# A change to a kernel

A Trainium2 kernel in raw Bass. Each change is traced through the code before it is run; then its result is given, and at the end why.

## The inputs

From the reference program:

~~~python
D_MODEL = 2048
BATCH = 1
SEQ = 256
DEPTH = 1
GRID_W = 64
D_ATTN = D_MODEL // 2
HEAD_DIM = 128
N_ATTN_HEADS = D_ATTN // HEAD_DIM
WIN_R = 8
WIN_C = 16
D_REC = D_MODEL - D_ATTN
REC_BLOCKS = 8
REC_BLOCK_W = D_REC // REC_BLOCKS
CONV_W = 4
C_RG = 8.0
D_IN_PROJ = 3 * D_ATTN + 2 * D_REC
D_FF = -(-8 * D_MODEL // (3 * 256)) * 256
D_PLE = 256
EPS = 1e-6
NEG_INF = -1e9
A_HEADS = D_MODEL // (2 * HEAD_DIM)
A_WIDTH = A_HEADS * HEAD_DIM
DILATED_PAIRS = ((128, 1), (512, 4), (2048, 16))
BLK = 128
ROPE_THETA = 500000.0
A_ROT_DIM = HEAD_DIM // 4
B_HEADS = D_MODEL // (2 * HEAD_DIM)
MLA_Q_RANK = D_MODEL // 4
MLA_KV_RANK = D_MODEL // 4
MLA_NOPE = 128
MLA_ROPE = 64
MLA_V = 128
B_WIDTH = B_HEADS * MLA_V
MIX_WIDTH = A_WIDTH + B_WIDTH
IN_SPLITS = [A_WIDTH, 2 * A_WIDTH, 3 * A_WIDTH, 3 * A_WIDTH + MLA_Q_RANK,
             3 * A_WIDTH + MLA_Q_RANK + MLA_KV_RANK]
IN_COLS = 3 * A_WIDTH + MLA_Q_RANK + MLA_KV_RANK + MLA_ROPE
PEER_HEADS = 8
PEER_N_KEYS = 128
def setup_inputs(seed=0):
    out = dict(first_inputs(seed))
    for name, value in second_inputs(seed + 1).items():
        if name != "x":
            out[name + "_2"] = value
    return out
def setup_inputs(seed=0):
    import zlib
    import numpy as np
    out = dict(_drawn_inputs(seed))
    spreads = {}
    factors = {'b_rg_a': 8.0, 'b_rg_i': 6.383, 'g_ple_pre': 3.607}
    for name, (base, spread) in spreads.items():
        noise = np.random.default_rng([zlib.crc32(name.encode()), seed]).standard_normal(out[name].shape)
        drawn = base * np.exp(spread * noise) if base else spread * noise
        out[name] = __import__('jax').numpy.asarray(drawn.astype(out[name].dtype))
    for name, factor in factors.items():
        out[name] = (out[name] * factor).astype(out[name].dtype)
    return out
~~~

## The kernel

This version passes the check below. Parts that the changes do not touch are left out, as marked.

~~~python
from contextlib import ExitStack, contextmanager
import numpy as np
import concourse.bass as bass
from concourse import mybir
ALU = mybir.AluOpType
ACT = mybir.ActivationFunctionType
AXX = mybir.AxisListType.X
F32 = mybir.dt.float32
F32R = mybir.dt.float32r
I32 = mybir.dt.int32
U32 = mybir.dt.uint32
P = 128
S = 256
T = S // P
D = 2048
KD = D // P
# ... lines 17 to 19 left out
GRID_W, ROWS = 64, S // 64
WIN_R, WIN_C = 8, 16
# ... lines 22 to 24 left out
KF = FF // P
# ... lines 26 to 29 left out
KL = LAT // P
# ... lines 31 to 35 left out
RAW = 4
PARTS = 4
# ... lines 38 to 41 left out
BAND = 512
CH = 2048
SLOTS = 8
DOWN = KF
# ... lines 46 to 48 left out
ADA_EARLY = 1
ADA_DOWN = ADA_EARLY + KF // 4
ADA_FFN = ADA_DOWN + 7
# ... lines 52 to 61 left out
def down_ada_ends(g):
    return next(m for m in range(DOWN) if (g - ADA_DOWN + 1) * KD <= down_ada(m).stop)
# ... lines 64 to 72 left out
N_IN = 40
N_WOUT = 16
# ... lines 75 to 91 left out
def build_program(nc, io):
    PLAN, N_CHUNKS = stream_plan()
    with ExitStack() as ctx:
# ... lines 95 to 101 left out
        def sem(name):
            if name not in sems:
                sems[name] = ctx.enter_context(nc.semaphore(name))
            return sems[name]
# ... lines 106 to 130 left out
        bank = [ctx.enter_context(nc.psum_tensor(f"bank{i}", [P, BAND], F32)) for i in range(8)]
# ... lines 132 to 193 left out
        def beside(name, over, lo_over, lo_first):
            gap = (place[lo_over] - place[over]) // 4 + lo_first
            both = rounded(name, over, 0, gap + KD * S)
            hi = both[:, 0:KD * S].rearrange("p (k s) -> p k s", k=KD)
            lo = both[:, gap:gap + KD * S].rearrange("p (k s) -> p k s", k=KD)
            def pair(k):
                at = both[:, k * S:(k + 1) * S]
                return bass.AP(tensor=at.tensor, offset=at.offset, ap=[list(at.ap[0]), [gap, 2], [1, S]])
            return hi, lo, pair
        h3_hi, h3_lo, h3_pair = beside("h3_both", "xT", "aux", 0)
        ffn_raw = [ring[:, i * CH:(i + 1) * CH] for i in range(RAW)]
        ffn_hi = [rounded(f"ffn_hi{i}", "ring", (RAW + i) * CH, CH)[:, :] for i in range(PARTS)]
        raw_lo = [rounded(f"raw_lo{i}", "ring", i * CH, CH)[:, :] for i in range(RAW)]
# ... lines 207 to 228 left out
        h2_hi, h2_lo, h2_pair = beside("h2_both", "xT", "big", 6144)
        raw, part_hi = ffn_raw, ffn_hi
        part_lo = [rounded(f"part_lo{n}", "nat" if n < 2 else "big", (n % 2) * CH, CH)[:, :] for n in range(PARTS)]
# ... lines 232 to 243 left out
        multiplied = sem("multiplied")
# ... lines 245 to 263 left out
        SPLIT_GU = N_IN + N_WOUT
# ... lines 265 to 267 left out
        SPLIT_PQ, SPLIT_EXP = SPLIT_P2 + P2_N, SPLIT_P2 + P2_N + 16
# ... lines 269 to 272 left out
        def wait_multiplied(eng, phase, j, it=0, per=0):
            eng.wait_ge(multiplied, PLAN[phase]["chunk"] + j + 1 + per * it)
        def out_no(phase, o):
            return PLAN[phase]["out"] + o
        def out_bank(phase, o):
            return bank[out_no(phase, o) % 4]
        def down_bank(o):
            return bank[out_no("down", o) % 4 + (4 if o < 4 else 0)]
        def ada_bank(g):
            return bank[0 if isinstance(g, int) and ADA_DOWN - 1 <= g < ADA_DOWN + 3 else 4]
        def wait_bank(pe, phase, o, it=0, per=0):
            n = out_no(phase, o) - 3
            if n > 0:
                pe.wait_ge(taken, n + per * it)
        def loop(eng, n):
            return eng.Fori(0, n)
        class Steps:
# ... lines 290 to 301 left out
            def loop(self, n, per):
                with self.eng.Fori(0, n) as it:
                    start, self.off = self.n, it * per
                    yield it
                    assert self.n == start + per, (self.n - start, per)
                self.off = 0
                self.n = start + n * per
# ... lines 309 to 315 left out
        def gain(name, first=0):
# ... lines 317 to 319 left out
            return ap.rearrange("p (r c) -> p r c", c=GRID_W)
        def split_products(out, hi, lo, x_hi, x_lo, start, stop):
            nc.tensor.matmul(out, hi, x_hi, start=start, stop=False)
            nc.tensor.matmul(out, hi, x_lo, start=False, stop=False)
            return nc.tensor.matmul(out, lo, x_hi, start=False, stop=stop)
# ... lines 325 to 330 stand in the diff
        def halves(ps):
            return ps[:, 0:2 * S].rearrange("p (a s) -> p s a", a=2)
        def wait_lo(eng, n):
# ... lines 334 to 351 stand in the diff
        def moving_chunk(n, out, lhs_hi, lhs_lo, first, last, halves=range(T), between=None, each=None):
            for k in range(4):
                if each:
                    each(k)
                if k == 2 and between:
                    between()
                ks = slice(k * BAND, (k + 1) * BAND)
                for t in halves:
                    m = split_products(out(t)[:, :], lhs_hi(k, t), lhs_lo(k, t), ffn_hi[n % PARTS][:, ks],
                                       raw_lo[n % RAW][:, ks], first and k == 0, last and k == 3)
            return m
        def moving_high_first(pe, n, out, lhs_hi, lhs_lo, first, last, halves=range(T), each=None):
            for k in range(4):
                if each:
                    each(k)
                for t in halves:
                    nc.tensor.matmul(out(t)[:, :], lhs_hi(k, t), ffn_hi[n % PARTS][:, k * BAND:(k + 1) * BAND],
                                     start=first and k == 0, stop=False)
                    nc.tensor.matmul(out(t)[:, :], lhs_lo(k, t), ffn_hi[n % PARTS][:, k * BAND:(k + 1) * BAND],
                                     start=False, stop=False)
            wait_lo(pe, n)
            for k in range(4):
                for t in halves:
                    m = nc.tensor.matmul(out(t)[:, :], lhs_hi(k, t), raw_lo[n % RAW][:, k * BAND:(k + 1) * BAND],
# ... lines 376 to 482 left out
        class PacedACT:
# ... lines 484 to 506 left out
            def out(self, h):
# ... lines 508 to 510 left out
                a.activation(self.hi[:, h, :], ps, ACT.Copy, scale=self.gain_of(h)).then_inc(sem(f"{kind}_hi"), 1)
# ... lines 512 to 514 left out
        TURN_AT = {"n1": 0, "h3": KD, "n4": 2 * KD, "n5": 3 * KD, "n6": 4 * KD, "h2": 4 * KD + 2 * KL}
        def split_turn_hi(a, name, n, hi, scale):
            for k in range(n):
                a.wait_ge(sem("x_turned"), TURN_AT[name] + k + 1)
                a.activation(hi[:, k, :], bank[4 + k % 4][:, 0:S], ACT.Copy, scale=scale(k)).then_inc(
                    sem("x_hi_out"), 1)
        def mod_hi(a, steps, name, k, hi):
            ps = bank[4 + k % 4][:, 0:S]
            a.wait_ge(sem("x_turned"), TURN_AT[name] + k + 1)
            if k % 2:
                if k >= 2:
                    a.wait_ge(sem("x_lo_out"), TURN_AT[name] + k - 1)
# ... lines 527 to 531 left out
        def mod_lo(v, steps, name, k, hi, lo):
            v.wait_ge(sem("x_hi_out"), TURN_AT[name] + k + 1)
            if k % 2 == 0:
                if k >= 2:
                    v.wait_ge(sem("x_lo_out"), TURN_AT[name] + k - 1)
                steps.link(v.tensor_scalar(pT[:, 0, :], bank[4 + k % 4][:, 0:S], modc[:, 0, k:k + 1], modc[:, 1, k:k + 1],
                                           ALU.mult, ALU.add))
            v.tensor_tensor(lo[:, k, :], pT[:, k % 2, :], hi[:, k, :].bitcast(F32), ALU.subtract).then_inc(
                sem("x_lo_out"), 1)
        def split_turn_lo(v, name, n, hi, lo, scale):
            for k in range(n):
                v.wait_ge(sem("x_hi_out"), TURN_AT[name] + k + 1)
                v.scalar_tensor_tensor(out=lo[:, k, :], in0=bank[4 + k % 4][:, 0:S], scalar=scale(k),
                                       in1=hi[:, k, :].bitcast(F32), op0=ALU.mult, op1=ALU.subtract).then_inc(
                    sem("x_lo_out"), 1)
            v.wait_ge(sem("x_lo_out"), TURN_AT[name] + n)
        @block.sync
        def _(sp_):
# ... lines 550 to 562 left out
            def raw_load(n, src):
                if n >= RAW:
                    sp_.wait_ge(multiplied, n - RAW + 1)
# ... lines 566 to 587 left out
            def down_load(m):
                sp_.wait_ge(multiplied, gu_end + m - RAW + 1)
                sp_.dma_start(ffn_raw[m % RAW], io["down"][m]).then_inc(raw_loaded[m % RAW], 16)
            def gateup_round(it, loads):
                for j in range(8):
                    if j < loads:
                        sp_.wait_ge(multiplied, SPLIT_GU + j + 1 + 8 * it)
# ... lines 595 to 608 left out
            for j in range(16):
                sp_.wait_ge(multiplied, SPLIT_PG + j - RAW + 1)
# ... lines 611 to 619 left out
            def raw_chunks(table, row0, before, rounds):
                with loop(sp_, rounds) as it:
                    for j in range(RAW):
                        sp_.wait_ge(sem("lo_ready"), before - RAW + j + 1 + RAW * it)
# ... lines 624 to 626 left out
            def expert_load(n):
                sp_.wait_ge(sem("lo_ready"), SPLIT_EXP + n - RAW + 1)
# ... lines 629 to 640 left out
            sp_.wait_ge(sem("mod_ready"), ADA_G)
# ... lines 642 to 651 left out
        def _(pe):
# ... lines 653 to 677 left out
            for k in range(KD):
                ks = slice(k * P, (k + 1) * P)
                pe.wait_ge(sem("x_lo_out"), TURN_AT["n1"] + k + 1)
# ... lines 681 to 684 left out
            m.then_inc(multiplied, 1)
# ... lines 686 to 710 left out
            for n in range(24, 32):
# ... lines 712 to 715 left out
                moving_chunk(n, lambda t: out_bank("v", 2 * c + t), of_half(x1_hi, 4 * q), of_half(x1_lo, 4 * q),
                             q == 0, q == 3).then_inc(multiplied, 1)
# ... lines 718 to 728 left out
            def wout_chunk(n, halves=range(T), between=None):
# ... lines 730 to 735 left out
                hi, lo = ((heads1_hi, heads1_lo), (rec1_hi, rec1_lo))[part]
                return moving_chunk(n, lambda t: wout_bank(2 * (i // 2) + t), of_half(hi, 4 * q),
                                    of_half(lo, 4 * q), q == 0, q == 1, halves, between)
# ... lines 739 to 744 left out
            def ada_sum(g, hi=ada_hi, lo=ada_lo):
                pe.wait_ge(sem("ada_sum"), g + 1)
                pe.matmul(ada_bank(g)[:, 0:ADA_W], ones_r, hi, start=True, stop=False)
                pe.matmul(ada_bank(g)[:, 0:ADA_W], ones_r, lo, start=False, stop=True).then_inc(sem("ada_rowsum"), 1)
            pe.wait_ge(sem("at1_lo"), 4)
            pe.wait_ge(taken, out_no("wout", 0))
            wout_chunk(N_IN, between=lambda: at1.values(NH - 1)).then_inc(multiplied, 1)
            pe.wait_ge(sem("at1_lo"), NH)
            for n in range(N_IN + 1, N_IN + 13):
                if n == N_IN + 8:
                    pe.wait_ge(sem("rec_lo_out"), RB)
                wout_chunk(n).then_inc(multiplied, 1)
# ... lines 757 to 762 left out
            for n in range(N_IN + 13, N_IN + 16):
                wout_chunk(n, (1,)).then_inc(multiplied, 1)
            pe.wait_ge(sem("h3_normed"), 2 * T)
            def h3_turn(k):
                for t in range(T):
                    m = pe.transpose(bank[4 + k % 4][:, t * P:(t + 1) * P], nat[:, t, k * P:(k + 1) * P], ident[:, :])
                m.then_inc(sem("x_turned"), 1)
            def gateup_round(it, first=False):
                for j in range(8):
                    if j == 1:
                        ada_sum(ADA_EARLY - 1 + it)
# ... lines 774 to 798 stand in the diff
            gateup_round(0, True)
            with loop(pe, KF // 4 - 1) as it:
                gateup_round(it + 1)
            pe.wait_ge(sem("mod_ready"), ADA_DOWN - 1)
            def down_chunk(m, halves=range(T), between=None):
                half, q, c = m // (2 * HID_Q), m // 2 % HID_Q, 2 * (m // (2 * HID_Q)) + m % 2
                high_first = m == DOWN - 1 and 0 in halves
                if 0 in halves:
                    pe.wait_ge(sem("hi_ready" if high_first else "lo_ready"), SPLIT_DOWN + m + 1)
                    pe.wait_ge(sem("hid_ready"), half * HID_Q + q + 1)
                    if q == 0 and half:
                        pe.wait_ge(sem("mod_ready"), ADA_DOWN + 3)
                parts = hid_part(half * HID_Q + q)
                if high_first:
# ... lines 813 to 815 left out
                for k in range(4):
                    if k == 2 and between:
                        between()
                    ks = slice(k * BAND, (k + 1) * BAND)
                    for t in halves:
                        ts = slice(t * P, (t + 1) * P)
                        i = split_products(down_bank(2 * c + t)[:, :], parts[:, 0, k, ts], parts[:, 1, k, ts],
                                           ffn_hi[m % PARTS][:, ks], raw_lo[m % RAW][:, ks],
                                           q == 0 and k == 0, q == HID_Q - 1 and k == 3)
                return i
            def down_sums(m):
                if m == 2:
                    pe.wait_ge(taken, out_no("down", 0))
                    ada_sum(ADA_DOWN - 1)
                for g in range(ADA_DOWN, ADA_FFN - 1):
                    if m == down_ada_ends(g):
                        if g >= ADA_DOWN + 3:
                            pe.wait_ge(taken, out_no("down", 4))
                        ada_sum(g)
            for m in range(DOWN - 3):
                down_chunk(m, between=lambda: down_sums(m)).then_inc(multiplied, 1)
            for m in range(DOWN - 3, DOWN):
                i = down_chunk(m, (0,))
                if m >= DOWN - 2:
                    i.then_inc(sem("down_half"), 1)
# ... lines 841 to 849 stand in the diff
                    m = pe.transpose(bank[4 + k % 4][:, t * P:(t + 1) * P], resid[:, t, k * P:(k + 1) * P], ident[:, :])
                m.then_inc(sem("x_turned"), 1)
            def n4_next(k):
                pe.wait_ge(sem("x_lo_out"), TURN_AT["n4"] + k + 1)
                if k + 4 < KD:
                    n4_turn(k + 4)
            def pgate_chunk(j, halves=range(T)):
                c, q = j // 4, j % 4
                if j == 4:
                    pe.wait_ge(sem("hi_ready"), SPLIT_PG + j + 1)
                    wait_bank(pe, "pgate", 2 * c + 1)
                    return moving_high_first(pe, SPLIT_PG + j, lambda t: out_bank("pgate", 2 * c + t),
# ... lines 862 to 865 left out
                        wait_bank(pe, "pgate", 2 * c + 1)
                return moving_chunk(SPLIT_PG + j, lambda t: out_bank("pgate", 2 * c + t), of_half(n4_hi, 4 * q),
                                    of_half(n4_lo, 4 * q), q == 0, q == 3, halves,
                                    each=(lambda k: n4_next(4 * q + k)) if c == 0 else None)
            for k in range(4):
# ... lines 871 to 876 stand in the diff
                    ada_sum(ADA_FFN)
            m.then_inc(sem("pgate_half"), 1)
            for j in range(13, 16):
                pgate_chunk(j, (1,)).then_inc(multiplied, 1)
            pe.wait_ge(sem("hn_ready"), 3)
            pe.wait_ge(sem("mod_ready"), ADA_U)
# ... lines 883 to 886 left out
            def x2_next(k):
                pe.wait_ge(sem("x_lo_out"), TURN_AT["n5"] + k + 1)
                if k + 4 < KD:
                    x2_turn(k + 4)
            def x2_chunk(i, phase, j, each=None, between=None):
                c, q = j // 4, j % 4
                wait_lo(pe, SPLIT_P2 + i)
                if q == 0:
                    wait_bank(pe, phase, 2 * c + 1)
                moving_chunk(SPLIT_P2 + i, lambda t: out_bank(phase, 2 * c + t), of_half(x2_hi, 4 * q),
                             of_half(x2_lo, 4 * q), q == 0, q == 3, between=between, each=each).then_inc(multiplied, 1)
            def lat_turn(k):
                pe.wait_ge(sem("lat_ready"), 1 + k // KL)
                if k >= 4:
                    pe.wait_ge(sem("x_lo_out"), TURN_AT["n6"] + k - 3)
# ... lines 902 to 904 left out
            def head_turn(e):
                turned, tv, ta = turn_sems("tq")
                if e == 0:
                    pe.wait_ge(sem("x_lo_out"), TURN_AT["n6"] + 2 * KL)
# ... lines 909 to 935 left out
            def lat_pairs(i, o, k0, x_between=None):
# ... lines 937 to 939 left out
                for s in range(4):
                    if s == 2 and x_between:
                        x_between()
                    for k in range(KL):
                        ks = slice((s * KL + k) * P, (s * KL + k + 1) * P)
# ... lines 945 to 947 left out
                m.then_inc(multiplied, 1)
            def lat_tokens(i, o, k0, between=None, each=None):
                wait_lo(pe, SPLIT_P2 + i)
                wait_bank(pe, "mla", o + 1)
                moving_chunk(SPLIT_P2 + i, lambda t: out_bank("mla", o + t), of_half(lat_hi, k0), of_half(lat_lo, k0),
                             True, True, between=between, each=each).then_inc(multiplied, 1)
# ... lines 954 to 1011 left out
            for k in range(KD):
                ks = slice(k * 64, k * 64 + P)
                m = paired_products(out_bank("kr", 0), ffn_hi[n % PARTS][:, ks], raw_lo[n % RAW][:, ks],
                                    x2_hi[:, k, :], x2_pair(k), k == 0, k == KD - 1)
            m.then_inc(multiplied, 1)
            def kr_turn():
                pe.wait_ge(sem("kr_summed"), 1)
                pe.wait_ge(sem("x_lo_out"), TURN_AT["n6"] + 2 * KL)
# ... lines 1020 to 1030 left out
            pe.wait_ge(sem("x_lo_out"), TURN_AT["n6"] + 2 * KL)
# ... lines 1032 to 1051 left out
            for j in range(8):
                wo_a_chunk(j).then_inc(multiplied, 1)
# ... lines 1054 to 1071 left out
            for b in range(5):
                wo_b_chunk(b, between=paced_before(OB_AT + b)).then_inc(multiplied, 1)
# ... lines 1074 to 1078 left out
            for b in range(5, 8):
                wo_b_chunk(b, (1,)).then_inc(multiplied, 1)
# ... lines 1081 to 1088 left out
            for it in range(2):
# ... lines 1090 to 1096 left out
                for j in range(8):
                    n = SPLIT_PQ + j + 8 * it
                    if n == SPLIT_PQ + 1:
                        pe.wait_ge(sem("hi_ready"), n + 1)
                        wait_bank(pe, "pq", j, it, 8)
                        for k in range(KD):
                            high_products(out_bank("pq", j)[:, 0:S], ffn_hi[n % PARTS][:, k * P:(k + 1) * P],
                                          h2_hi[:, k, :], h2_lo[:, k, :], k == 0)
# ... lines 1105 to 1108 left out
                    for k in range(KD):
                        if n == SPLIT_PQ + 1:
                            m = nc.tensor.matmul(out_bank("pq", j)[:, 0:S], raw_lo[n % RAW][:, k * P:(k + 1) * P],
                                                 h2_hi[:, k, :], start=False, stop=k == KD - 1)
                            continue
                        ks = slice(k * P, (k + 1) * P)
                        if n == SPLIT_PQ:
                            pe.wait_ge(sem("x_lo_out"), TURN_AT["h2"] + k + 1)
                            if k + 4 < KD:
                                h2_turn(k + 4)
                        m = split_products(out_bank("pq", j)[:, 0:S], ffn_hi[n % PARTS][:, ks], raw_lo[n % RAW][:, ks],
                                           h2_hi[:, k, :], h2_lo[:, k, :], k == 0, k == KD - 1)
                    m.then_inc(multiplied, 1)
                    if j:
                        key_scores(j - 1)
# ... lines 1124 to 1137 stand in the diff
                for j in range(PARTS):
                    dots_of_block(j + PARTS, it)
            dots_of_block(ADA_U_FIRST, 0)
            for g in range(ADA_U, ADA_G):
                first = ADA_U_FIRST + 1 + (g - ADA_U) * KD
                with loop(pe, KD // PARTS) as it:
# ... lines 1144 to 1146 left out
                ada_sum(g, ada_hi_u, ada_lo_u)
# ... lines 1148 to 1150 left out
            pe.wait_ge(sem("mod_ready"), ADA_G)
            def values_of_block(j, it, start=False, stop=False):
                pe.wait_ge(sem("lo_ready"), SPLIT_EXP + NEB + j + 1 + PARTS * it)
                if j % 2 == 0:
                    pe.wait_ge(sem("coef_ready"), j // 2 + 1 + PARTS // 2 * it)
                for t in reversed(range(T)):
                    if start and t == 0:
                        pe.wait_ge(sem("gelu_done"), NEB)
                    for c in range(D // BAND):
                        ts = slice((j % 2) * S + t * P, (j % 2) * S + (t + 1) * P)
                        cs = slice(c * BAND, (c + 1) * BAND)
                        b = j // 2 % 2
                        m = split_products(bank[4 * t + c][:, :], coef_hi[:, b, ts], coef_lo[:, b, ts],
                                           part_hi[j % PARTS][:, cs], part_lo[j % PARTS][:, cs], start, stop)
                m.then_inc(sem("expert_used"), 1)
            for j in range(PARTS):
                values_of_block(j, 0, start=j == 0)
            with loop(pe, NEB // PARTS - 2) as it:
                for j in range(PARTS):
                    values_of_block(PARTS + j, it)
            for t in range(T):
                for j in range(NEB - PARTS, NEB):
                    if t == 0:
                        pe.wait_ge(sem("lo_ready"), SPLIT_EXP + NEB + j + 1)
                        if j % 2 == 0:
                            pe.wait_ge(sem("coef_ready"), j // 2 + 1)
                    for c in range(D // BAND):
                        ts = slice((j % 2) * S + t * P, (j % 2) * S + (t + 1) * P)
                        cs = slice(c * BAND, (c + 1) * BAND)
                        b = j // 2 % 2
                        m = split_products(bank[4 * t + c][:, :], coef_hi[:, b, ts], coef_lo[:, b, ts],
                                           part_hi[j % PARTS][:, cs], part_lo[j % PARTS][:, cs], False, j == NEB - 1)
# ... lines 1183 to 1185 left out
        def _(a):
# ... lines 1187 to 1198 left out
            def copy_out(phase, o, dst, it=0, per_chunks=0, chunk=0, func=ACT.Copy, width=BAND, signal=True):
                wait_multiplied(a, phase, chunk, it, per_chunks)
# ... lines 1201 to 1204 left out
            def upper_in(n):
                a.wait_ge(raw_loaded[n % RAW], 16 * (n // RAW + 1))
                if n >= PARTS:
                    a.wait_ge(multiplied, n - PARTS + 1)
                a.activation(ffn_hi[n % PARTS], ffn_raw[n % RAW], ACT.Copy).then_inc(sem("hi_ready"), 1)
            def ada_upper(g, acc=ada_acc, hi=ada_hi):
                a.wait_ge(sem("ada_used"), ADA_SLOTS + KD * g + KD)
                a.wait_ge(sem("ada_rowsum"), g + 1)
                a.activation(hi, acc, ACT.Copy).then_inc(sem("ada_rounded"), 1)
# ... lines 1214 to 1227 left out
            for k in range(KD):
                a.wait_ge(sem("x_turned"), TURN_AT["n1"] + k + 1)
# ... lines 1230 to 1317 left out
            a.wait_ge(multiplied, N_IN)
# ... lines 1319 to 1359 left out
            for t in range(T):
# ... lines 1361 to 1368 left out
                if t == 0:
                    upper_in(SPLIT_GU)
            split_turn_hi(a, "h3", KD, h3_hi, gain("g_ffn_pre"))
            def ffn_upper(j, it=0):
                a.wait_ge(raw_loaded[j % RAW], 16 * ((SPLIT_GU + j) // RAW + 1) + 32 * it)
                wait_multiplied(a, "gateup", j - PARTS, it, 8)
                a.activation(ffn_hi[j % PARTS], ffn_raw[j % RAW], ACT.Copy).then_inc(sem("hi_ready"), 1)
            def gated(it, uppers):
                for j in range(4):
# ... lines 1378 to 1381 left out
                    for c in (2 * j, 2 * j + 1):
                        if c == 7:
                            ada_upper(ADA_EARLY + it)
# ... lines 1385 to 1388 left out
            def down_upper(m):
                a.wait_ge(raw_loaded[m % RAW], 16 * ((SPLIT_DOWN + m) // RAW + 1))
                wait_multiplied(a, "down", m - PARTS)
                a.activation(ffn_hi[m % PARTS], ffn_raw[m % RAW], ACT.Copy).then_inc(sem("hi_ready"), 1)
            def hidden_hi(n):
                if n >= 2:
                    wait_multiplied(a, "down", 2 * (n - 2) + 1)
                a.wait_ge(taken, out_no("gateup", 8 * (n % HID_Q) + 8))
# ... lines 1397 to 1399 left out
            with loop(a, KF // 4 - 1) as it:
# ... lines 1401 to 1407 left out
                             accum_out=ssq[:, o % 2, o // 2:o // 2 + 1]).then_inc(taken, 1)
            for m in range(4, DOWN):
                if m % 2 == 0 and 2 <= m // 2 < 2 * HID_Q:
                    hidden_hi(m // 2)
# ... lines 1412 to 1418 stand in the diff
                a.wait_ge(raw_loaded[j % RAW], 16 * ((SPLIT_PG + j) // RAW + 1))
                wait_multiplied(a, "pgate", j - PARTS)
                a.activation(ffn_hi[j % PARTS], ffn_raw[j % RAW], ACT.Copy).then_inc(sem("hi_ready"), 1)
            def down_squares(t):
                for c in (2, 3):
                    if t == 0:
                        a.wait_ge(sem("down_half"), c - 1)
                    else:
                        wait_multiplied(a, "down", DOWN - 4 + c)
# ... lines 1428 to 1437 left out
            def n4_upper(k):
                a.wait_ge(sem("x_turned"), TURN_AT["n4"] + k + 1)
# ... lines 1440 to 1450 left out
                    pgate_upper(1 + q)
                for k in range(4):
                    n4_upper(4 * q + k)
            pgate_upper(4)
# ... lines 1455 to 1460 stand in the diff
                elif t == 0:
                    a.wait_ge(sem("pgate_half"), 1)
                else:
                    wait_multiplied(a, "pgate", 15)
                a.activation(nat[:, t, c * BAND:(c + 1) * BAND], out_bank("pgate", 2 * c + t)[:, :], ACT.Sigmoid,
                             scale=st[:, 24 + t:25 + t]).then_inc(taken, 1)
            for j in range(4, 16):
# ... lines 1468 to 1474 left out
                if j == 13:
                    ada_upper(ADA_FFN)
# ... lines 1477 to 1503 left out
            def lat_out(c):
                for t in range(T):
                    wait_multiplied(a, "lat", 4 * c + 3)
                    ps = out_bank("lat", 2 * c + t)
# ... lines 1508 to 1511 left out
            def lat_upper(k):
                a.wait_ge(sem("x_turned"), TURN_AT["n6"] + k + 1)
# ... lines 1514 to 1525 left out
            def pair_out(i, o, half):
                for s in range(2):
                    at = (4 * (i % 2) + 2 * s) * S
                    wait_multiplied(a, "mla", i - UQR_AT)
                    a.activation(aux[:, half, at:at + 2 * S], out_bank("mla", o + s)[:, :], ACT.Copy).then_inc(taken, 1)
# ... lines 1531 to 1614 left out
            def query(j, it):
# ... lines 1616 to 1618 left out
                a.activation(qb[:, j % 2, :], out_bank("pq", j)[:, 0:S], ACT.Copy).then_inc(taken, 1)
# ... lines 1620 to 1631 left out
            def upper(j, it=0, first=False):
                a.wait_ge(raw_loaded[j % RAW], 16 * (SPLIT_EXP // RAW + j // RAW + 1) + 16 * it)
                if not first:
                    a.wait_ge(sem("expert_used"), j - PARTS + 1 + PARTS * it)
                a.activation(part_hi[j % PARTS], raw[j % RAW], ACT.Copy).then_inc(
                    sem("hi_ready"), 1)
# ... lines 1638 to 1666 left out
            def coefficients_hi(q, it=0, first=False):
                a.wait_ge(sem("coef_raw"), q + 1 + PARTS // 2 * it)
                if not first:
                    a.wait_ge(sem("expert_used"), NEB + 2 * q - 2 + PARTS * it)
# ... lines 1671 to 1691 left out
        def _(v):
# ... lines 1693 to 1731 left out
            def lower_in(n, part=None):
                v.wait_ge(sem("hi_ready"), n + 1)
# ... lines 1734 to 1738 left out
                else:
                    i.then_inc(sem("lo_ready"), 1)
# ... lines 1741 to 1743 left out
            for k in range(KD):
                v.wait_ge(sem("x_hi_out"), TURN_AT["n1"] + k + 1)
                v.scalar_tensor_tensor(out=x1_lo[:, k, :], in0=bank[4 + k % 4][:, 0:S], scalar=x_gain(k),
                                       in1=x1_hi[:, k, :].bitcast(F32), op0=ALU.mult, op1=ALU.subtract).then_inc(
                    sem("x_lo_out"), 1)
# ... lines 1749 to 1796 left out
            def x_sum(m):
                phase, j = ("xr", "q", "k")[m // 8], m % 8
                wait_multiplied(v, phase, j)
                v.tensor_reduce(places[m], halves(out_bank(phase, j)), AXX, ALU.add).then_inc(taken, 1)
# ... lines 1801 to 1868 left out
            def ada(k, g, ring_=ada_ring, acc=ada_acc):
                s = k % ADA_SLOTS
                v.wait_ge(ada_loaded[s // 2], 16 * (KD // ADA_SLOTS) * g + 16 * (k // ADA_SLOTS + 1))
                if k == 0:
                    if not isinstance(g, int) or g:
                        v.wait_ge(sem("ada_sum"), g)
# ... lines 1875 to 1880 left out
            def ada_end(g, acc=ada_acc, hi=ada_hi, lo=ada_lo):
                v.wait_ge(sem("ada_rounded"), g + 1)
                v.wait_ge(sem("ada_rowsum"), g + 1)
                v.tensor_tensor(lo, acc, hi.bitcast(F32), ALU.subtract).then_inc(sem("ada_sum"), 1)
            def ada_row(g):
                v.wait_ge(sem("ada_rowsum"), g + 2)
                v.wait_ge(sem("mod_b_in"), 16 * g + 16)
                v.tensor_tensor(mod_row[0:1, :], ada_bank(g)[0:1, 0:ADA_W], mod_row[0:1, :], ALU.add).then_inc(
                    sem("mod_ready"), 1)
# ... lines 1890 to 1952 left out
            def summed(c, it):
                wait_multiplied(v, "gateup", c, it, 8)
                ps = out_bank("gateup", c)
                if c % 2 == 0:
                    v.wait_ge(taken, out_no("gateup", 0) + c - 2 + it * 8)
# ... lines 1958 to 1965 left out
            def ffn_lower(j, it=0):
                v.wait_ge(sem("hi_ready"), SPLIT_GU + j + 1 + 8 * it)
                v.tensor_tensor(raw_lo[j % RAW], ffn_raw[j % RAW], ffn_hi[j % PARTS].bitcast(F32), ALU.subtract)\
                    .then_inc(sem("lo_ready"), 1)
            def gateup_round(it, first=False, last=False):
                for c in range(8):
# ... lines 1972 to 1976 left out
                    if c == 1:
                        ada_row(ADA_EARLY - 1 + it)
# ... lines 1979 to 1984 left out
                ada_end(ADA_EARLY + it)
            def down_lower(m):
                v.wait_ge(sem("hi_ready"), SPLIT_DOWN + m + 1)
                v.tensor_tensor(raw_lo[m % RAW], ffn_raw[m % RAW], ffn_hi[m % PARTS].bitcast(F32), ALU.subtract)\
                    .then_inc(sem("lo_ready"), 1)
# ... lines 1990 to 1996 left out
            with steps.loop(KF // 4 - 2, 4) as it:
                gateup_round(it + 1)
            gateup_round(KF // 4 - 1, last=True)
            for m in range(3, DOWN):
                if m % 2 == 0 and 2 <= m // 2 < 2 * HID_Q:
                    hidden_lo(m // 2)
                if 2 * HID_Q + 6 <= m < 2 * HID_Q + 10:
                    o = m - 2 * HID_Q - 6
                    cs = slice(o // 2 * BAND, (o // 2 + 1) * BAND)
                    v.wait_ge(taken, out_no("down", o) + 1)
                    v.wait_ge(sem("row_in"), 16 * (T + 3))
                    mark(v.tensor_tensor(nat[:, o % 2, cs], nat[:, o % 2, cs], aux[:, 1, cs], ALU.mult))
                if m == 3:
                    ada_row(ADA_DOWN - 1)
# ... lines 2011 to 2017 stand in the diff
                    if not ended or ADA_DOWN + i // KD == ended[0]:
                        ada(i % KD, ADA_DOWN + i // KD)
                if m < DOWN - 3:
                    down_lower(m)
                for g in ended:
                    ada_end(g)
                    for i in down_ada(m):
                        if ADA_DOWN + i // KD > g:
                            ada(i % KD, ADA_DOWN + i // KD)
            for g in range(ADA_DOWN, ADA_FFN - 1):
                if down_ada_ends(g) + 3 >= DOWN:
                    ada_row(g)
            def pgate_lower(j):
                v.wait_ge(sem("hi_ready"), SPLIT_PG + j + 1)
                v.tensor_tensor(raw_lo[j % RAW], ffn_raw[j % RAW], ffn_hi[j % PARTS].bitcast(F32), ALU.subtract)\
                    .then_inc(sem("lo_ready"), 1)
# ... lines 2034 to 2040 left out
            def down_taken(t, c):
                cs = slice(c * BAND, (c + 1) * BAND)
                v.wait_ge(sem("down_sq"), 2 * t + c - 1)
                v.tensor_tensor(nat[:, t, cs], down_bank(2 * c + t)[:, :], aux[:, 1, cs], ALU.mult).then_inc(taken, 1)
            def add_piece(t, c):
                cs = slice(c * BAND, (c + 1) * BAND)
# ... lines 2047 to 2052 left out
                one_root(t, D, EPS, st[:, t:t + 1], lambda: down_taken(t, 3))
                v.wait_ge(taken, out_no("down", 6 + 2 * t))
            n4_gain = gain("g_ple_pre")
            def n4_lower(k):
                v.wait_ge(sem("x_hi_out"), TURN_AT["n4"] + k + 1)
# ... lines 2058 to 2068 stand in the diff
            add_piece(1, 0)
            add_piece(1, 1)
            for q in range(4):
                for k in range(4):
                    n4_lower(4 * q + k)
                if q < 2:
                    add_piece(1, 2 + q)
                pgate_lower(1 + q)
            v.wait_ge(sem("ssq_in"), 16)
            link(v.tensor_copy(st[:, 0:1], st[:, 4:5]))
# ... lines 2079 to 2084 stand in the diff
                v.wait_ge(taken, out_no("pgate", 2 * c + t) + 1)
                link(v.tensor_tensor(nat[:, t, s], nat[:, t, s], ple[:, t, s], ALU.mult))
                link(v.tensor_tensor_reduce(ple[:, t, s], nat[:, t, s], nat[:, t, s], 1.0, 0.0, ALU.mult, ALU.add,
                                            ssq[:, t, c:c + 1]))
            def gated_row(c, t):
                s = slice(c * BAND, (c + 1) * BAND)
                mark(v.tensor_tensor(nat[:, t, s], nat[:, t, s], aux[:, 0, s], ALU.mult))
            for j in range(4, 16):
                if j % 4 == 3:
                    for t in range(T):
                        gated_piece(j // 4 - 1, t)
# ... lines 2096 to 2102 stand in the diff
                    ada(2 * (j - 5), ADA_FFN)
                    ada(2 * (j - 5) + 1, ADA_FFN)
                if j == 13:
                    ada_end(ADA_FFN)
            ada_row(ADA_FFN)
# ... lines 2108 to 2172 left out
            def lat_lower(k):
                v.wait_ge(sem("x_hi_out"), TURN_AT["n6"] + k + 1)
                v.scalar_tensor_tensor(out=lat_lo[:, k, :], in0=bank[4 + k % 4][:, 0:S], scalar=lat_gain(k),
                                       in1=lat_hi[:, k, :].bitcast(F32), op0=ALU.mult, op1=ALU.subtract).then_inc(
                    sem("x_lo_out"), 1)
# ... lines 2178 to 2240 left out
            for i in range(3, P2_N - 3):
# ... lines 2242 to 2247 left out
                if i == 10:
                    wait_multiplied(v, "kr", 0)
                    v.tensor_reduce(krT, halves(out_bank("kr", 0)[0:64, :]), AXX, ALU.add).then_inc(taken, 2)
                    v.wait_ge(taken, out_no("qk2", 0))
                    v.memset(mxs[:, 0, 0:1], 0.0).then_inc(sem("kr_summed"), 1)
                if i == 17:
                    v.wait_ge(sem("kr_out"), 1)
                    v.wait_ge(sem("mod_out"), 16 * ADA_U)
# ... lines 2256 to 2356 left out
            def lower(j, it=0):
                v.wait_ge(sem("hi_ready"), SPLIT_EXP + j + 1 + PARTS * it)
                v.tensor_tensor(part_lo[j % PARTS], raw[j % RAW],
                                part_hi[j % PARTS].bitcast(F32), ALU.subtract).then_inc(sem("lo_ready"), 1)
# ... lines 2361 to 2405 left out
            def dots_summed(j, it=0):
                v.wait_ge(sem("expert_used"), j + 1 + PARTS * it)
# ... lines 2408 to 2495 left out
            for j in range(WOVEN, NEB):
# ... lines 2497 to 2507 left out
                if i in (KD + 2, 2 * KD + 2, 3 * KD + 2, 4 * KD + 2):
# ... lines 2509 to 2511 left out
                    v.tensor_tensor(mod_rows_u[0:1, at:at + ADA_W], ada_bank(g)[0:1, 0:ADA_W],
                                    mod_rows_u[0:1, at:at + ADA_W], ALU.add).then_inc(sem("mod_ready"), 1)
# ... lines 2514 to 2539 left out
        def _(g_):
# ... lines 2541 to 2558 left out
            for half in range(2):
                q = slice(GRID_W * half, GRID_W * (half + 1))
                rest = GRID_W - WIN_C
                lo = bias1[q, :, :, WIN_C:GRID_W].rearrange("p h r c -> p (h r) c")
                hi = bias1[q, :, :, 0:rest].rearrange("p h r c -> p (h r) c")
                for n, (ap, base, step) in enumerate(((lo, rest - 1 + WIN_C // 2, -1), (hi, WIN_C // 2 - GRID_W, 1))):
                    g_.wait_ge(multiplied, 13 + 2 * half + n)
# ... lines 2566 to 2572 left out
            g_.wait_ge(multiplied, N_IN)
            for t in range(T):
                g_.dma_start(resid[:, t, :], io["x"][0, t * P:(t + 1) * P, :]).then_inc(sem("row_in"), 16)
            g_.wait_ge(multiplied, N_IN + 8)
            row_in(aux[:, 0, :], "g_mix_post", sem("row_in"))
            def mod_piece(g):
                at = bass.ds(g * ADA_W, ADA_W) if not isinstance(g, int) else slice(g * ADA_W, (g + 1) * ADA_W)
                flat = mod_dram.rearrange("(o m) d -> o (m d)", o=1)
                if not isinstance(g, int):
                    g_.wait_ge(sem("mod_out"), 16 * g)
                    g_.nop(nofuse=True)
                g_.dma_start(mod_row[0:1, :], io["b_ada"][:, at]).then_inc(sem("mod_b_in"), 16)
                g_.wait_ge(sem("mod_ready"), g + 1)
                g_.nop(nofuse=True)
                g_.dma_start(flat[:, at], mod_row[0:1, :]).then_inc(sem("mod_out"), 16)
            mod_piece(0)
            with loop(g_, ADA_DOWN + 1) as it:
# ... lines 2590 to 2599 stand in the diff
                    g_.dma_start(modc[:, n, :], mod_dram[m].rearrange("(k p) -> p k", p=P)).then_inc(
                        sem("modc_in"), 16)
            mod_piece(ADA_FFN)
            g_.wait_ge(sem("mod_out"), 16 * ADA_U)
            g_.dma_start(masks.rearrange("p m t k -> p (m t k)"), io["masks"]).then_inc(sem("misc_in"), 16)
            g_.dma_start(subk.rearrange("p a k -> p (a k)"), io["subk"]).then_inc(sem("sk_in"), 16)
            g_.wait_ge(multiplied, SPLIT_P2)
            row_in(gain_row, None, sem("rows_in"), mod_dram[G1:G1 + 1, :])
            g_.wait_ge(sem("x_hi_out"), TURN_AT["n5"] + KD)
            g_.wait_ge(sem("x_lo_out"), TURN_AT["n5"] + KD)
# ... lines 2610 to 2615 left out
            for n in range(ZERO_PIECES):
                g_.wait_ge(multiplied, SPLIT_P2 + QK_AT + 2 * n)
# ... lines 2618 to 2621 left out
            g_.wait_ge(multiplied, SPLIT_P2 + OB_AT)
# ... lines 2623 to 2632 left out
            for q in range(QUARTERS):
                h0 = 2 * q
                g_.wait_ge(sem("chosen"), q + 1)
                with loop(g_, 2) as it:
# ... lines 2637 to 2651 left out
            g_.wait_ge(sem("mod_ready"), ADA_G)
# ... lines 2653 to 2662 left out
            g_.wait_ge(sem("expert_used"), NEB)
# ... lines 2664 to 2695 left out
    first = [stationary(xr), stationary(q), stationary(k), moving(v), stationary(yg),
             moving(f["w_out"][0]).reshape(4, 2, 2, P, CH).transpose(1, 0, 2, 3, 4).reshape(N_WOUT, P, CH)]
# ... lines 2698 to 2748 left out
~~~

## The check

Each version is built for the chip and then run in the instruction-level simulator with its race detector on. The run must end, and the outputs must be finite and agree with the reference within bounds. A version can fail by a data race, a semaphore race, a deadlock, NaN or inf, wrong values, a read of memory that it has not written, or a refusal by the build. The simulator fills memory that was never written with NaN and refuses most reads of bytes that still belong to an earlier tile. The race detector takes semaphore waits and drains, with what follows from them, as order. Queue order serves between TensorE's matmuls and transposes, except in the row-tile case below; on another engine it does not order a compute instruction's write after an earlier compute instruction's read, whatever the distance. It also counts as data races, when nothing orders them, two engines on one PSUM bank and 32-partition quadrant, reads included; two matmuls from different row tiles of one tiling mode into one bank and quadrant; and two Pool instructions in which different Q7 cores both read or both write the same 16 partitions, the cores being counted from each operand's start partition. A wait on an engine's compute instruction covers its earlier compute instructions. Most reads of SBUF or PSUM bytes last written under another tensor's name are refused, padding included.

## Change 1, to the kernel above

~~~diff
--- before.py
+++ after.py
@@ -325,6 +325,14 @@
         def paired_products(out, hi, lo, x_hi, x_pair, start, stop):
             nc.tensor.matmul(out[:, 0:2 * S], hi, x_pair, start=start, stop=False)
             return nc.tensor.matmul(out[:, S:2 * S], lo, x_hi, start=False, stop=stop)
+        def high_pass(out, hi, x_pair):
+            for k in range(KD):
+                nc.tensor.matmul(out[:, 0:2 * S], hi[:, k * P:(k + 1) * P], x_pair(k), start=k == 0, stop=False)
+        def low_pass(out, lo, x_hi):
+            for k in range(KD):
+                m = nc.tensor.matmul(out[:, S:2 * S], lo[:, k * P:(k + 1) * P], x_hi[:, k, :], start=False,
+                                     stop=k == KD - 1)
+            return m
         def high_products(out, hi, x_hi, x_lo, start):
             nc.tensor.matmul(out, hi, x_hi, start=start, stop=False)
             nc.tensor.matmul(out, hi, x_lo, start=False, stop=False)
@@ -334,18 +342,23 @@
             eng.wait_ge(sem("lo_ready"), n + 1)
         def stationary_chunk(pe, phase, j, x_hi, x_lo, between=None, pair=None):
             n = PLAN[phase]["chunk"] + j
+            if pair:
+                pe.wait_ge(sem("hi_ready"), n + 1)
+                wait_bank(pe, phase, j)
+                high_pass(out_bank(phase, j), ffn_hi[n % PARTS], pair)
+                wait_lo(pe, n)
+                if between:
+                    between()
+                low_pass(out_bank(phase, j), raw_lo[n % RAW], x_hi).then_inc(multiplied, 1)
+                return
             wait_lo(pe, n)
             wait_bank(pe, phase, j)
             for k in range(KD):
                 if k == KD // 2 and between:
                     between()
                 ks = slice(k * P, (k + 1) * P)
-                if pair:
-                    m = paired_products(out_bank(phase, j), ffn_hi[n % PARTS][:, ks], raw_lo[n % RAW][:, ks],
-                                        x_hi[:, k, :], pair(k), k == 0, k == KD - 1)
-                else:
-                    m = split_products(out_bank(phase, j)[:, 0:S], ffn_hi[n % PARTS][:, ks], raw_lo[n % RAW][:, ks],
-                                       x_hi[:, k, :], x_lo[:, k, :], k == 0, k == KD - 1)
+                m = split_products(out_bank(phase, j)[:, 0:S], ffn_hi[n % PARTS][:, ks], raw_lo[n % RAW][:, ks],
+                                   x_hi[:, k, :], x_lo[:, k, :], k == 0, k == KD - 1)
             m.then_inc(multiplied, 1)
         def wo_b_bank(c, t):
             return bank[4 + t] if c == 2 else out_bank("wo", 2 * (c == 1) + t)
@@ -774,25 +787,19 @@
                     if first and j == 0:
                         for k in range(4):
                             h3_turn(k)
-                    high_first = first and j == 1
-                    pe.wait_ge(sem("hi_ready" if high_first else "lo_ready"), SPLIT_GU + j + 1 + 8 * it)
+                    turning = first and j == 0
+                    pe.wait_ge(sem("lo_ready" if turning else "hi_ready"), SPLIT_GU + j + 1 + 8 * it)
                     wait_bank(pe, "gateup", j, it, 8)
-                    if high_first:
-                        for k in range(KD):
-                            nc.tensor.matmul(out_bank("gateup", j)[:, 0:2 * S], ffn_hi[j][:, k * P:(k + 1) * P], h3_pair(k),
-                                             start=k == 0, stop=False)
-                        wait_lo(pe, SPLIT_GU + j)
-                        for k in range(KD):
-                            m = nc.tensor.matmul(out_bank("gateup", j)[:, S:2 * S], raw_lo[j][:, k * P:(k + 1) * P],
-                                                 h3_hi[:, k, :], start=False, stop=k == KD - 1)
-                        m.then_inc(multiplied, 1)
+                    if not turning:
+                        high_pass(out_bank("gateup", j), ffn_hi[j % PARTS], h3_pair)
+                        pe.wait_ge(sem("lo_ready"), SPLIT_GU + j + 1 + 8 * it)
+                        low_pass(out_bank("gateup", j), raw_lo[j % RAW], h3_hi).then_inc(multiplied, 1)
                         continue
                     for k in range(KD):
                         ks = slice(k * P, (k + 1) * P)
-                        if first and j == 0:
-                            pe.wait_ge(sem("x_lo_out"), TURN_AT["h3"] + k + 1)
-                            if k + 4 < KD:
-                                h3_turn(k + 4)
+                        pe.wait_ge(sem("x_lo_out"), TURN_AT["h3"] + k + 1)
+                        if k + 4 < KD:
+                            h3_turn(k + 4)
                         m = paired_products(out_bank("gateup", j), ffn_hi[j % PARTS][:, ks], raw_lo[j % RAW][:, ks],
                                             h3_hi[:, k, :], h3_pair(k), k == 0, k == KD - 1)
                     m.then_inc(multiplied, 1)
@@ -841,9 +848,7 @@
             for m in range(DOWN - 3, DOWN):
                 i = down_chunk(m, (1,))
                 i.then_inc(multiplied, 1)
-                if m == DOWN - 3:
-                    ada_sum(ADA_FFN - 1)
-            pe.wait_ge(sem("mod_ready"), ADA_FFN)
+            pe.wait_ge(sem("mod_ready"), ADA_FFN - 1)
             def n4_turn(k):
                 pe.wait_ge(sem("resid_piece"), 8 + 4 + k // 4 + 1)
                 for t in range(T):
@@ -871,6 +876,8 @@
                 n4_turn(k)
             for j in range(13):
                 pgate_chunk(j).then_inc(multiplied, 1)
+                if j == 6:
+                    ada_sum(ADA_FFN - 1)
             for j in range(13, 16):
                 m = pgate_chunk(j, (0,))
                 if j == 13:
@@ -1124,14 +1131,12 @@
                 key_scores(7)
             pe.wait_ge(taken, out_no("pq", 16))
             def dots_of_block(j, it, first=False):
-                pe.wait_ge(sem("lo_ready"), SPLIT_EXP + j + 1 + PARTS * it)
+                pe.wait_ge(sem("hi_ready"), SPLIT_EXP + j + 1 + PARTS * it)
                 if not first:
                     pe.wait_ge(sem("gelu_done"), j - 3 + PARTS * it)
-                for k in range(KD):
-                    ks = slice(k * P, (k + 1) * P)
-                    m = paired_products(bank[j % 4], part_hi[j % PARTS][:, ks], part_lo[j % PARTS][:, ks],
-                                        h2_hi[:, k, :], h2_pair(k), k == 0, k == KD - 1)
-                m.then_inc(sem("expert_used"), 1)
+                high_pass(bank[j % 4], part_hi[j % PARTS], h2_pair)
+                pe.wait_ge(sem("lo_ready"), SPLIT_EXP + j + 1 + PARTS * it)
+                low_pass(bank[j % 4], part_lo[j % PARTS], h2_hi).then_inc(sem("expert_used"), 1)
             for j in range(PARTS):
                 dots_of_block(j, 0, True)
             with loop(pe, WOVEN // PARTS - 1) as it:
@@ -1412,7 +1417,7 @@
                 if 2 * HID_Q + 2 <= m < 2 * HID_Q + 6:
                     down_out(m - 2 * HID_Q - 2)
                 down_upper(m)
-                for g in range(ADA_DOWN, ADA_FFN):
+                for g in range(ADA_DOWN, ADA_FFN - 1):
                     if m == down_ada_ends(g):
                         ada_upper(g)
             def pgate_upper(j):
@@ -1455,6 +1460,7 @@
             a.wait_ge(sem("down_sq"), 4)
             resid_squares(8, (1,), down_junk)
             root()
+            ada_upper(ADA_FFN - 1)
             def gate_out(c, t):
                 if c < 3:
                     wait_multiplied(a, "pgate", 4 * c + 3)
@@ -2011,7 +2017,7 @@
                 for g in range(ADA_DOWN, ADA_FFN):
                     if m == down_ada_ends(g) + 3:
                         ada_row(g)
-                ended = [g for g in range(ADA_DOWN, ADA_FFN) if m == down_ada_ends(g)]
+                ended = [g for g in range(ADA_DOWN, ADA_FFN - 1) if m == down_ada_ends(g)]
                 if m >= DOWN - 3:
                     down_lower(m)
                 for i in down_ada(m):
@@ -2058,11 +2064,10 @@
                 v.scalar_tensor_tensor(out=n4_lo[:, k, :], in0=bank[4 + k % 4][:, 0:S], scalar=n4_gain(k),
                                        in1=n4_hi[:, k, :].bitcast(F32), op0=ALU.mult, op1=ALU.subtract).then_inc(
                     sem("x_lo_out"), 1)
+            pgate_lower(0)
             down_scale(0)
             for c in range(4):
                 add_piece(0, c)
-            ada_row(ADA_FFN - 1)
-            pgate_lower(0)
             v.wait_ge(sem("ssq_in"), 12)
             link(v.tensor_reduce(st[:, 4:5], ssq[:, 0:1, :], AXX, ALU.add))
             down_scale(1)
@@ -2079,6 +2084,7 @@
             link(v.tensor_reduce(st[:, 1:2], ssq[:, 1:2, :], AXX, ALU.add))
             roots(D, EPS, dst=24)
             v.memset(mxs[:, 0, 0:1], 0.0).then_inc(sem("root_taken"), 1)
+            ada_end(ADA_FFN - 1)
             v.wait_ge(sem("ple_stored"), 32)
             def gated_piece(c, t):
                 s = slice(c * BAND, (c + 1) * BAND)
@@ -2096,7 +2102,9 @@
                         gated_row(j // 4 - 1, t)
                 if j > 4:
                     pgate_lower(j)
-                if j == 8:
+                if j == 9:
+                    ada_row(ADA_FFN - 1)
+                if j == 14:
                     v.wait_ge(sem("modc_in"), 32)
                     v.tensor_scalar(modc[:, 0, :], modc[:, 0, :], 1.0, None, ALU.add).then_inc(sem("modc_ready"), 1)
                 if 5 <= j < 13:
@@ -2590,10 +2598,12 @@
                 mod_piece(it + 1)
             row_in(aux[:, 1, :], "g_ffn_post", sem("row_in"))
             row_in(aux[:, 0, :], "g_ple_post", sem("row_in"))
-            with loop(g_, ADA_FFN - ADA_DOWN - 2) as it:
+            with loop(g_, ADA_FFN - ADA_DOWN - 3) as it:
                 mod_piece(it + ADA_DOWN + 2)
             g_.wait_ge(sem("hid_ready"), 2 * HID_Q)
             g_.dma_start(ple.rearrange("p t c -> p (t c)"), ple_dram).then_inc(sem("ple_stored"), 16)
+            g_.wait_ge(sem("mod_out"), 16 * (ADA_FFN - 1))
+            mod_piece(ADA_FFN - 1)
             g_.wait_ge(sem("mod_out"), 16 * ADA_FFN)
             with nc.allow_non_contiguous_dma(reason="two short vectors by channel"):
                 for n, m in enumerate((SC1, SH1)):
~~~

### Trace

1. The hunks in order.
- New helpers `high_pass` and `low_pass`: 16 matmuls over all 512 columns, then 16 over columns 256..511.
- `stationary_chunk` with `pair`: waits `hi_ready`, then `lo_ready`; `between` sits between the passes.
- `gateup_round` on PE: every chunk except the turning one uses the two passes.
- PE: `ada_sum(ADA_FFN - 1)` moves from the down tail to after pgate chunk 6; the `mod_ready` wait before n4 falls to `ADA_FFN - 1`.
- `dots_of_block`: two passes on `bank[j % 4]`.
- ACT: `ada_upper(ADA_FFN - 1)` moves behind `root()`.
- DVE: `ended` loses its last group; `pgate_lower(0)` moves before `down_scale(0)`; `ada_end` goes behind the roots; `ada_row` to j == 9; the modc work from j == 8 to j == 14.
- Pool: the piece loop is one trip shorter; `mod_piece(ADA_FFN - 1)` comes after the ple load.

2. Constants: FF = 22*256 = 5632, KF = DOWN = 44, ADA_DOWN = 1 + 11 = 12, ADA_FFN = 19. The moved group is 18. `ada_bank(18)` is bank 4, since 18 lies outside 11..15.

3. Arithmetic of the split passes. `x_pair(k)` puts x_hi in columns 0..255 and x_lo in 256..511. The matmul at k = 0 has start over all 512 columns, which covers the bank. `low_pass` adds lo*x_hi into 256..511 with start=False, so the bits are set there and it accumulates. The terms match `paired_products`; only the order differs. The Trainium skill's PSUM page says a `first_mm` clears one whole bank: does `between` open a group in this bank? It ran inside the open group before too, at k == 8, so the same bank was already open around it. The group's only start is still at k = 0.

4. Operands of the high pass. `hi_ready >= n+1` covers `ffn_hi[n % 4]`. The moving pair also reads x_lo, which DVE writes. Was `lo_ready` the only cover? For gateup, chunk 0 waits `x_lo_out >= TURN_AT["h3"] + k + 1` for all 16 k. For n1 the first chunk does the same, and for h2 chunk `SPLIT_PQ` does. For x2, `x2_next` waits up to k. Covered.

5. Slot reuse. ACT rewrites `ffn_hi[j % 4]` after `multiplied` of chunk n-4, which `low_pass` raises with its last matmul. PE matmuls finish in order, so the high pass is covered. `raw_lo` is rewritten by a load gated on the same count. Closed.

6. Gateup counts. First round j = 1: `hi_ready >= SPLIT_GU + 2`, `wait_bank`, high pass, `lo_ready >= SPLIT_GU + 2`. A middle round, it = 5, j = 3: both at `SPLIT_GU + 44`. Last, it = 10, j = 7: `SPLIT_GU + 88`. `ffn_lower` waits only for `hi_ready` of that chunk, and nothing on DVE waits for the high pass, so there is no cycle. j = 0 of the first round keeps `lo_ready` and the turns.

7. Dots. Bank j % 4 is rewritten after `gelu_done >= j - 3`, block j-4 finished, or for the first four after `taken >= out_no("pq", 16)`. Could the removed leading `lo_ready` have covered the DVE read of that bank? The sum is read in `dots_summed` and gelu follows from it; the gelu lines are left out, but the explicit bank gate is the `gelu_done` one. `expert_used` still rises once per block, so `upper` and `dots_summed` count alike.

8. PE before n4. `mod_ready >= 18` means `ada_row(17)` has read bank 4. `n4_turn` writes banks 4..7 and waits `resid_piece`. Group 18 has not yet touched bank 4, so the lower number suffices.

9. `ada_sum(18)` after j = 6 overwrites bank 4, last filled by turn k = 12. PE waited in chunk 3 for `x_lo_out >= TURN_AT["n4"] + 16`; `n4_lower` itself waits for `x_hi_out`, so both ACT and DVE reads are behind. pgate outputs are in banks 0..3. No collision.

10. Operands of group 18. `ada_sum(18)` waits `ada_sum >= 19`, raised by DVE `ada_end(18)`. That waits `ada_rounded >= 19` (ACT after `root()`) and `ada_rowsum >= 19`. `ada_row(g)` waits for g + 2, so the count starts one ahead and 19 is met by `ada_sum(17)`, in the down phase. The rounding waits `ada_used` for the sixteen `ada(k, 18)`, issued in the down loop. With 18 absent from `ended`, `not ended` issues them all, or the tail loop does if 17 ends at the same m. All are issued.

11. Does the untouched `range(ADA_DOWN, ADA_FFN)` in the row loop call `ada_row(18)` early? The before version called it explicitly as well, and piece counts permit only one, so `down_ada_ends(18) + 3 >= 44`; the loop never reaches it. Once only, at j == 9.

12. Group 19 behind it. `ada(0, 19)` at j = 5 waits `ada_sum >= 19`, raised earlier in DVE's stream, and `ada_end(18)` had waited for ACT's read of acc. `ada_upper(19)` and `ada_end(19)` wait `ada_rowsum >= 20`, i.e. PE's read of hi and lo. `ada_sum(19)` at j = 13 waits for `ada_end(19)`, issued after `ada_row(18)` in DVE order, so bank 4 is free.

13. Cycle test for j == 9. `ada_row(18)` needs PE past chunk 6, whose lowers DVE issued by j = 6. `mod_b_in >= 304` needs Pool past piece 17, `hid_ready` and the ple load: no pgate dependence. At j == 14 `modc_in >= 32` needs `mod_out >= 304`, from piece 18, whose `mod_ready` 19 came at j == 9. `mod_piece(19)` follows the modc loads, and `ada_row(19)` follows the loop. No cycle; the old j == 8 place would have closed one.

14. Pool. Pieces 1..13, then 14..17, four trips. `mod_out >= 288` before the static `mod_piece(18)` protects `mod_row` from the outgoing DMA of 17; `mod_out >= 304` does so for 19. All increments are awaited in full.

15. The ple load is no longer behind `mod_ready` 19, which followed `down_scale(0)`. Its own gate is `hid_ready >= 2 * HID_Q`. What ple lies over is left out. The old gate did not order the load against the t = 1 halves or `down_scale(1)` either, so hidden parts, nat and aux cannot be under it. Only storage last used between hidden 21 and the old `ada_row(ADA_FFN - 1)` could be exposed; none is printed.

16. `pgate_lower(0)` before `down_scale(0)` waits `hi_ready >= SPLIT_PG + 1`. `pgate_upper(0)` itself needs only its load and chunk 40 multiplied. Its place on ACT is in lines left out: behind the t = 0 root it would deadlock, as `down_scale(0)` calls `one_root`; before that root it is safe. The printed lines do not show which.

17. `ada_acc` now lives through the n4 phase. `down_junk` and the storage of acc are left out; no printed write hits acc there.

18. No fault follows from the printed lines. The riskiest new access is `ada_sum(18)` into bank 4 amid pgate, closed by the `x_lo_out` waits in `n4_next` and by `ada_row` preceding `ada_end(19)`. The remaining doubt is a deadlock from step 16, then the ple load of step 15. The forecast is a pass.

Verdict before the run: it passes the check (chance of passing: 77 in 100).

### Result

The version passed the check. It also gave the right result on a Trainium2 chip.

## Why change 1 passed

A near version deadlocked:

~~~text
DeadlockException: Deadlock detected!
simulate(): machine quiescent with 40 timeline(s) still parked — deadlock:
  core 0 I-11313: parked on SemWait { wait: SyncWait { sync_type: semaphore, id: 204, ant_name: Some("raw_loaded1"), wait_mode: sem_ge_imm, wait_value: Some(800), wait_reg: None }, receive_overhead_ns: 4 }
  core 0 I-14584: parked on SemWait { wait: SyncWait { sync_type: semaphore, id: 178, ant_name: Some("ple_stored"), wait_mode: sem_ge_imm, wait_value: Some(32), wait_reg: None }, receive_overhead_ns: 11 }
[cut]
~~~

From that version to this one:

~~~diff
--- before.py
+++ after.py
@@ -2599,8 +2599,10 @@
             row_in(aux[:, 1, :], "g_ffn_post", sem("row_in"))
             row_in(aux[:, 0, :], "g_ple_post", sem("row_in"))
-            with loop(g_, ADA_FFN - ADA_DOWN - 2) as it:
+            with loop(g_, ADA_FFN - ADA_DOWN - 3) as it:
                 mod_piece(it + ADA_DOWN + 2)
             g_.wait_ge(sem("hid_ready"), 2 * HID_Q)
             g_.dma_start(ple.rearrange("p t c -> p (t c)"), ple_dram).then_inc(sem("ple_stored"), 16)
+            g_.wait_ge(sem("mod_out"), 16 * (ADA_FFN - 1))
+            mod_piece(ADA_FFN - 1)
             g_.wait_ge(sem("mod_out"), 16 * ADA_FFN)
             with nc.allow_non_contiguous_dma(reason="two short vectors by channel"):
~~~

The easiest place to break was the Pool order around the ple load. DVE now issues `ada_row(ADA_FFN - 1)`, group 18, at `j == 9`, behind `v.wait_ge(sem("ple_stored"), 32)`. Pool's `mod_piece(18)` waits `mod_ready` >= 19, which only that row supplies.

In the near version the loop had 19 - 12 - 2 = 5 trips, pieces 14 to 18, ahead of the ple load. Pool therefore waited for DVE's row, while DVE waited for the second `ple_stored` increment behind Pool's wait. The message names the parked wait for `ple_stored` 32; Pool's wait is not in its uncut part and follows from the code.

The parked `raw_loaded1` 800 fits as a consequence (likely). It is ACT's wait for pgate chunk 9, whose load needs chunk 5 multiplied, and DVE lowers chunk 5 only after the ple wait.

This version runs 4 trips, pieces 14 to 17. The ple load then needs only `hid_ready` and the earlier pieces, and `mod_piece(ADA_FFN - 1)` follows it. `g_.wait_ge(sem("mod_out"), 16 * (ADA_FFN - 1))`, 288, keeps the bias load off `mod_row` while piece 17 leaves. The deciding rule comes from the code: an engine's stream stops at an unmet wait, so a wait must not precede what its producer needs.

The trace in hindsight. The forecast was right. Steps 13 and 14 come closest: Pool's order and the counts 288 and 304 are correct. The real risk is only partly closed, because no step sets `v.wait_ge(sem("ple_stored"), 32)` before `ada_row(18)`. Step 18 instead calls bank 4 the riskiest access.

Step 15 is false in part: "The old gate did not order the load against the t = 1 halves". Old `ada_sum(18)` followed chunk 41's t = 1 half, so that half was ordered; chunks 42 and 43 were not. Step 2 gives the range of bank 0 as 11..15; `ADA_DOWN - 1 <= g < ADA_DOWN + 3` is 11 to 14, and group 18 is in bank 4 either way.

The storage of ple and acc (steps 15 and 17) and the place of `pgate_upper(0)` (step 16) rested on left-out lines. Step 11 inferred the end of group 18. The pass settles these for the simulator, and the chip gave the right result.

To carry over. When a producer is moved later on one engine, list every wait it now stands behind, and check that the other engine supplies each of them before it waits for that producer.
